# A change to a kernel

A Trainium2 kernel in raw Bass. Each change is traced through the code before it is run; then its result is given, and at the end why.

## The inputs

From the reference program:

~~~python
D_MODEL = 1024
BATCH = 1
SEQ = 512
DEPTH = 1
GRID_W = 64
CTX_LEN = 256
EPS = 1e-6
N_MOD = 6
F32 = jnp.float32
GLA_HEADS = 4
GLA_DK = 128
GLA_DV = 256
GLA_QK = GLA_HEADS * GLA_DK
GLA_V = GLA_HEADS * GLA_DV
GLA_RANK = 16
GLA_TAU = 16.0
GLA_CHUNK = 64
FNET_GROUPS = 4
FNET_WIDTH = D_MODEL
FNET_GROUP_DIM = FNET_WIDTH // FNET_GROUPS
SSD_INNER = 2 * D_MODEL
SSD_HEADDIM = 64
SSD_HEADS = SSD_INNER // SSD_HEADDIM
SSD_GROUPS = 4
SSD_STATE = 128
SSD_CONV = 5
SSD_CONV_DIM = SSD_INNER + 2 * SSD_GROUPS * SSD_STATE
SSD_CHUNK = 64
N_EXPERTS = 16
N_EXPERT_GROUPS = 4
EXPERTS_PER_GROUP = N_EXPERTS // N_EXPERT_GROUPS
TOP_K = 2
D_FF_EXPERT = 512
PROJ_SIZES = (
    GLA_QK,
    GLA_QK,
    GLA_V,
    GLA_V,
    GLA_RANK,
    GLA_RANK,
    FNET_WIDTH,
    SSD_INNER,
    SSD_CONV_DIM,
    SSD_HEADS,
    SSD_HEADS,
    D_MODEL,
    D_MODEL,
    D_MODEL,
)
D_IN_PROJ = sum(PROJ_SIZES)
kernel_name = 'hybrid_gla_fnet_ssd_moe_diffusion_trunk'
~~~

The reference program's inputs, by name, type and shape:

~~~text
x: float32 [1, 512, 1024]
c: float32 [1, 1024]
ctx: float32 [1, 256, 1024]
c_ctx: float32 [1024]
ada_w: float32 [1, 1024, 6144]
ada_b: float32 [1, 6144]
norm1_g: float32 [1, 1024]
norm2_g: float32 [1, 1024]
w_in: float32 [1, 1024, 12384]
gla_a_w: float32 [1, 2, 16, 512]
gla_a_b: float32 [1, 2, 512]
gla_norm_g: float32 [1, 256]
gla_proj: float32 [1, 1024, 1024]
fnet_proj: float32 [1, 1024, 1024]
ssd_conv_w: float32 [1, 5, 3072]
ssd_conv_b: float32 [1, 3072]
ssd_dt_bias: float32 [1, 2, 32]
ssd_a_log: float32 [1, 2, 32]
ssd_d: float32 [1, 32]
ssd_norm_g: float32 [1, 2048]
ssd_proj: float32 [1, 2048, 1024]
w_out: float32 [1, 1024, 1024]
router_w: float32 [1024, 16]
router_b: float32 [16]
exp_w1: float32 [1, 16, 1024, 512]
exp_w3: float32 [1, 16, 1024, 512]
exp_w2: float32 [1, 16, 512, 1024]
final_g: float32 [1024]
~~~

## The kernel

This version passes the check below. Parts that the changes do not touch are left out, as marked.

~~~python
from contextlib import ExitStack
import numpy as np
import concourse.bass as bass
from concourse import mybir
F32 = mybir.dt.float32
BF16 = mybir.dt.bfloat16
I32 = mybir.dt.int32
ALU = mybir.AluOpType
ACT = mybir.ActivationFunctionType
AX = mybir.AxisListType
P = 128
D = 1024
T = 512
C = 256
NT = C + T
KD = D // P
TL = T // P
TC = C // P
TT = TL + TC
# ... lines 20 to 25 left out
SI, SHD, SH, SG, SN, SK = 2048, 64, 32, 4, 128, 5
HPG = SH // SG
GW = HPG * SHD
SGN = SG * SN
SCD = SI + 2 * SGN
NE, NG, EPG, FF = 16, 4, 4, 512
# ... lines 32 to 35 left out
FG = D // 4
BIG = 1e30
ROWS_A_TILE = 128
# ... lines 39 to 50 left out
def build(nc, a, out):
    with ExitStack() as ctx:
# ... lines 53 to 56 left out
        psum = ctx.enter_context(nc.psum_tensor("psum", [P, 8 * 512], F32))
        top = [0]
        def view(off, dims):
            n = int(np.prod(dims))
            v = arena[:, off:off + n]
            if len(dims) == 1:
                return v
            names = "abcde"[:len(dims)]
            return v.rearrange(f"p ({' '.join(names)}) -> p {' '.join(names)}", **dict(zip(names, dims)))
        def alloc(*dims):
            off = top[0]
            top[0] += int(np.prod(dims))
            top[0] += top[0] % 2
            assert top[0] <= W, top[0]
            return view(off, dims)
# ... lines 72 to 83 left out
        base = top[0]
        hT = alloc(KD, NT)
        phase_base = top[0]
# ... lines 87 to 95 left out
        xs = alloc(TT, D)
        pos = alloc(TL, D)
        junk = alloc(D)
        modrow = alloc(4 * 512)
        top[0] = phase_base
        dt = alloc(TT, 2 * SH)
        acs = alloc(TT, 2 * SH)
        eacs = alloc(TT, 2 * SH)
# ... lines 104 to 110 stand in the diff
        LAT = C + 6
        raw = [alloc(RAW) for _ in range(2)]
        cacc = alloc(RAW)
        xcT = alloc(NT)
# ... lines 115 to 117 left out
        xtok = alloc(TT, GW)
        xw = [alloc(GW) for _ in range(2)]
        xdt = alloc(TL, GW)
        yacc = alloc(TL, GW)
# ... lines 122 to 124 left out
        S = [alloc(GW) for _ in range(2)]
        vtmp = alloc(GW)
        sz = alloc(TL, GW)
# ... lines 128 to 131 left out
        top[0] = phase_base
        gateT = alloc(KD, T)
        mT = alloc(KD, T)
        gate_top = top[0]
        top[0] = gate_top
# ... lines 137 to 159 left out
        top[0] = gate_top
# ... lines 161 to 163 left out
        At = alloc(TL, D)
# ... lines 165 to 169 left out
        top[0] = base
        xr = alloc(TL, D)
        g1row = alloc(D)
        g2row = alloc(D)
        assert top[0] <= phase_base
        pos2 = view(phase_base, (TL, D))
        h2T = view(phase_base, (KD, T))
        top[0] = gate_top
        frow = alloc(D)
        yo = alloc(TL, D)
# ... lines 180 to 195 left out
        XT = alloc(KD, ROWS_A_TILE)
        sg = alloc(FF // P, ROWS_A_TILE)
        heT = alloc(FF // P, ROWS_A_TILE)
# ... lines 199 to 211 left out
        def S_(name):
            if name not in made:
                made[name] = sem(name)
            return made[name]
# ... lines 216 to 219 left out
        def bank(key):
            b, n, _ = place[key]
            return psum[:, b * 512:(b + n) * 512]
        def is_full(key):
            return full[place[key][0]], place[key][2] + 1
        def is_free(key):
            return free[place[key][0]], place[key][2] + 1
        def open_(pe, key, n=1, lo=0, hi=8):
            b = nxt.get((lo, hi), lo)
            if b + n > hi:
                b = lo
            nxt[(lo, hi)] = b + n if b + n < hi else lo
            for o in dict.fromkeys(owner[b:b + n]):
                if o is not None:
                    pe.wait_ge(*is_free(o))
            assert key not in place, key
            place[key] = (b, n, turn[b])
            turn[b] += 1
            owner[b:b + n] = [key] * n
            return bank(key)
# ... lines 240 to 256 left out
        ORDER = ([0, 1, 2, 3, 4, 5], [1, 0, 5, 4, 3, 2])
# ... lines 258 to 283 left out
        def _(pe):
            mmul = nc.tensor.matmul
# ... lines 286 to 385 left out
            def y_turn(g):
                pe.wait_ge(S_("yz_ready"), (g + 1) * TL)
                for m in range(4):
                    key = ("yT", g, m)
                    ps = open_(pe, key)
                    for c in range(TL):
                        ins = nc.tensor.transpose(ps[:, c * P:(c + 1) * P], yacc[:, c, m * P:(m + 1) * P], ident)
                    ins.then_inc(is_full(key)[0], 1)
            for g in range(SG):
                if g:
                    project_C(g)
                slot = full_strip(pe, w_in, X0 + g * GW)
                for m in range(4):
                    project_T(slot, m, hT, ("x", g, m), nctx=True)
                    strip_used(("x", g, m))
                    if m == 0:
                        pe.wait_ge(S_("BT_ready"), g + 1)
                        for half in range(2):
                            key = ("Btok", g, half)
                            ps = open_(pe, key)
                            for t in range(3):
                                tt = half * 3 + t
                                ins = nc.tensor.transpose(ps[:, t * P:(t + 1) * P], BT[:, tt * P:(tt + 1) * P], ident)
                            ins.then_inc(is_full(key)[0], 1)
                    if m == 1:
# ... lines 411 to 413 left out
                        for c in range(TL):
                            ins = mmul(ps[:, c * P:(c + 1) * P], BT[:, C + c * P:C + (c + 1) * P],
# ... lines 416 to 419 left out
                slot = full_strip(pe, w_in, Z0 + g * GW)
                z_done = [0]
                def z_part(n):
                    for q in range(z_done[0], z_done[0] + n):
# ... lines 424 to 427 left out
                        ins = mmul(bank(key)[:, :], hT[:, k, (TC + t) * P:(TC + t + 1) * P], slot[:, k, :],
# ... lines 429 to 435 left out
                def rows_of(d, h):
                    key = ("R", g, d, h)
                    ps = open_(pe, key, 1, 0, 2)
                    hh = g * HPG + h
                    pe.wait_ge(*is_free(("acsT", d)))
                    ins = mmul(ps[:, :], selb[0:3 * SH, hh:hh + 1].to_broadcast([3 * SH, P]),
                               rowsT[0:3 * SH, d, :], start=True, stop=True)
                    ins.then_inc(is_full(key)[0], 1)
                def state_step(d, i, lo, hi):
                    t = ORDER[d][i]
                    if i >= 2:
                        key = ("off", g, d, i)
                        ps = open_(pe, key, 1, lo, hi)
                        pe.wait_ge(*is_free(("kv", g, d, i - 1)))
                        ins = mmul(ps[:, :], CT[:, (t - TC) * P:(t - TC + 1) * P], S[(i - 1) % 2][:, :],
                                   start=True, stop=True)
                        ins.then_inc(is_full(key)[0], 1)
                    if i < 5:
# ... lines 454 to 456 left out
                        ins = mmul(ps[:, :], Btok[:, t, :], xw[i % 2][:, :], start=True, stop=True)
                        ins.then_inc(is_full(key)[0], 1)
                for i in range(6):
                    state_step(0, i, 4, 8)
                    z_part(Z_STATES[i])
# ... lines 462 to 468 stand in the diff
                        if h + 2 < HPG:
                            rows_of(d, h + 2)
                        if d == 0 and h < 6:
                            state_step(1, h, 2, 3)
                        pe.wait_ge(S_("M_ready"), n + 1)
                        for c in range(TL):
                            ins = mmul(yb[:, c * 512 + h * SHD:c * 512 + (h + 1) * SHD], mm[n % NM][:, c, :],
                                       xdt[:, c, h * SHD:(h + 1) * SHD], start=True, stop=True)
                        if h < HPG - 1:
# ... lines 478 to 490 left out
            for c in range(TL):
                ins = mmul(ps[:, c * P:(c + 1) * P], small[:, c:c + 1].to_broadcast([P, P]), ident,
# ... lines 493 to 503 left out
            for j in range(2):
                keys = [("pc", j * 4 + m) for m in range(4)]
                for kh in range(2):
                    slot = full_strip(pe, a["ssd_proj"][0], j * 512, 512, kh * D, D)
                    if kh == 0:
                        pss = [open_(pe, k) for k in keys]
                    for m in range(4):
                        for k in range(KD):
                            ins = mmul(pss[m][:, :], slot[:, k, m * P:(m + 1) * P], yT[:, kh * KD + k, :],
# ... lines 513 to 531 left out
            for d in range(2):
                key = ("lr", d)
                ps = open_(pe, key, 2)
                for c0, c1, o in ((C, NT, 0), (0, C, T)):
                    for k in range(KD):
                        ins = mmul(ps[0:GR, o:o + c1 - c0], wsmall[:, k, d * GR:(d + 1) * GR], hT[:, k, c0:c1],
# ... lines 538 to 645 left out
            for r in range(TL):
# ... lines 647 to 649 left out
                for g in range(4):
                    o = ps[:, g * FG:(g + 1) * FG]
                    for k in range(2):
                        ins = mmul(o, src[:, 2 * g + k, (r % 2) * P:(r % 2 + 1) * P], f[:, k, :],
                                   start=(k == 0), stop=(k == 1))
                        if r == 2 and k == 0:
                            for q in range(2):
                                mmul(ps[0:1, g * FG:(g + 1) * FG], uT[:, 2 * g + q, T // 2:T // 2 + 1], fC[:, q, :],
# ... lines 658 to 661 left out
            for m in range(KD):
                key = ("fy", m)
                ps = open_(pe, key)
                for r in range(TL):
                    ins = mmul(ps[:, :], At[:, r, m * P:(m + 1) * P], fT[:, r, :], start=(r == 0), stop=(r == TL - 1))
# ... lines 667 to 673 left out
            for m in range(32):
                ins = mmul(ps[:, m:m + 1], ada_acc[:, m // 4, m % 4 * P:(m % 4 + 1) * P], ones[:, 0:1],
# ... lines 676 to 678 left out
            for c, name in ((2, "g1"), (5, "g2")):
                for j in range(2):
                    key = (name, j)
                    ps = open_(pe, key)
                    for m in range(4):
                        ins = mmul(ps[:, m * P:(m + 1) * P],
                                   mod[:, c * KD + j * 4 + m, 0:1].to_broadcast([P, P]), ident, start=True, stop=True)
# ... lines 686 to 691 left out
            for k in range(KD):
# ... lines 693 to 695 left out
                for t in range(TL):
                    ins = nc.tensor.transpose(ps[:, t * P:(t + 1) * P], yo[:, t, k * P:(k + 1) * P], ident)
# ... lines 698 to 703 left out
            for t in range(TL):
                for k in range(KD):
                    ins = mmul(ps[:, t * NE:(t + 1) * NE], h2T[:, k, t * P:(t + 1) * P], rw[:, k, :],
# ... lines 707 to 710 left out
            for t in range(TL):
                for b in range(t):
                    mmul(ps[:, t * NE:(t + 1) * NE], ones, slot_of[:, b, :], start=(b == 0), stop=False)
                mmul(ps[:, t * NE:(t + 1) * NE], mask[0], slot_of[:, t, :], start=(t == 0), stop=True)
            for t in range(TL):
                ins = mmul(ps[:, TL * NE:(TL + 1) * NE], ones, slot_of[:, t, :], start=(t == 0), stop=(t == TL - 1))
            ins.then_inc(is_full(("rank",))[0], 1)
            R = ROWS_A_TILE
            psG = open_(pe, ("G",), 1, 0, 1)
            psU = open_(pe, ("U",), 1, 1, 2)
            psX = open_(pe, ("X",), 2, 2, 4)
            psD = open_(pe, ("D",), 2, 4, 6)
            def turn_x():
                for k in range(KD):
                    ins = nc.tensor.transpose(psX[:, k * R:(k + 1) * R], xrow[0:R, k * P:(k + 1) * P],
                                              ident[0:R, 0:R])
                ins.then_inc(S_("x_turned"), 1)
# ... lines 728 to 730 left out
            with pe.Fori(0, NE // 2) as pair:
                for par in range(2):
# ... lines 733 to 736 left out
                    pe.wait_ge(S_("w_in%d" % par), pair * 48 + 48)
                    pe.sem_inc(S_("pe_passed"), 1)
                    with pe.Fori(lo, hi) as j:
                        pe.wait_ge(S_("x_ready"), j + 1)
                        for m in range(FF // P):
                            for w, ps in ((w1, psG), (w3, psU)):
# ... lines 743 to 753 stand in the diff
                            for k in range(FF // P):
                                ins = mmul(psD[:, half * 512:(half + 1) * 512], heT[:, k, :],
                                           w2[:, k, half * 512:(half + 1) * 512],
                                           start=(k == 0), stop=(k == FF // P - 1))
                        ins.then_inc(S_("down_full"), 1)
        @block.sync
        def _(sp):
            sp.dma_start(col, a["cols"]).then_inc(S_("cols_in"), 16)
            for n, (pieces, _) in enumerate(strips):
                if n >= NS:
                    key = strips[n - NS][1]
                    if key[0] == "sem":
                        sp.wait_ge(S_(key[1]), key[2])
                    else:
                        sp.wait_ge(*is_full(key))
                for dst, src in pieces:
                    sp.dma_start(dst(ring[n % NS]), src).then_inc(strip_in[n % NS], 16)
                if n == 0:
                    sp.dma_start(row, a["rows"]).then_inc(S_("rows_in"), 16)
            sp.wait_ge(S_("phase_done"), ENG * 4)
            def weights(e, par, names, slots):
                for name, i in zip(names, slots):
                    src = a[name][0, e] if isinstance(e, int) else a[name][0, bass.ds(e, 1), :, :].rearrange("o r n -> (o r) n")
                    k = FF // P if name == "exp_w2" else KD
                    sp.dma_start(wmem[par][i].rearrange("p (k n) -> p k n", k=k),
                                 src.rearrange("(k p) n -> p k n", p=P)).then_inc(S_("w_in%d" % par), 16)
            weights(0, 0, ("exp_w1", "exp_w3", "exp_w2"), (0, 1, 2))
            for n in range(len(strips) - NS, len(strips)):
                sp.wait_ge(*is_full(strips[n][1]))
            weights(1, 1, ("exp_w1", "exp_w3", "exp_w2"), (0, 1, 2))
            sp.wait_ge(S_("tiles_known"), 1)
            with sp.Fori(1, NE // 2) as pair:
# ... lines 786 to 792 stand in the diff
            for i in range(TL // 2):
                for t, name in ((i, "out_ready"), (TL // 2 + i, "out_ready_act")):
                    sp.wait_ge(S_(name), i + 1)
                    sp.dma_start(out[0, t * P:(t + 1) * P, :], yo[:, t, :]).then_inc(S_("out_sent"), 16)
            sp.wait_ge(S_("out_sent"), 16 * TL)
        @block.scalar
        def _(act):
            run = nc.scalar.activation
            n_ = [0]
            def step(ins):
                n_[0] += 1
                ins.then_inc(S_("act_step"), 1)
                act.wait_ge(S_("act_step"), n_[0])
            act.dma_start(xs[:, 0:TC, :], a["ctx"][0].rearrange("(t p) d -> p t d", p=P)).then_inc(S_("ctx_in"), 16)
            for t in range(TL):
                act.dma_start(xs[:, TC + t, :], a["x"][0, t * P:(t + 1) * P, :]).then_inc(S_("x_in%d" % t), 16)
# ... lines 809 to 815 left out
            run(c_("c"), c_("c"), ACT.Silu).then_inc(S_("c_act"), 1)
# ... lines 817 to 856 left out
            run(eacs, acs, ACT.Exp).then_inc(S_("acs_exps"), 1)
# ... lines 858 to 871 left out
            for g in range(SG):
                def silu_conv(kind, m, rn):
                    act.wait_ge(S_("conv_done"), rn + 1)
                    if kind == "x":
                        blk = g * 4 + m
                        bias = c_("conv_b")[:, blk:blk + 1]
                        prev = ("xtok", g, m - 1, 1) if m else (("xtok", g - 1, 3, 1) if g else None)
                        if prev:
                            act.wait_ge(*is_full(prev))
                        run(xcT[:, 0:C], cacc[:, 0:C], ACT.Silu, bias=bias)
                        run(xcT[:, C:NT], cacc[:, C + 4:C + 4 + T], ACT.Silu, bias=bias).then_inc(S_("xc_ready"), 1)
                    elif kind == "B":
# ... lines 884 to 886 left out
                        run(BT[:, 0:C], cacc[:, 0:C], ACT.Silu, bias=bias)
                        run(BT[:, C:NT], cacc[:, C + 4:C + 4 + T], ACT.Silu, bias=bias).then_inc(S_("BT_ready"), 1)
                    else:
                        if g:
                            act.wait_ge(*is_full(("off", g - 1, 1, 5)))
                        run(CT, cacc[:, C + 4:C + 4 + T], ACT.Silu, bias=c_("conv_b")[:, 20 + g:21 + g]).then_inc(S_("CT_ready"), 1)
# ... lines 893 to 899 stand in the diff
                        act.wait_ge(*is_full(key))
                        ps = bank(key)
                        run(xtok[:, half * 3:half * 3 + 3, m * P:(m + 1) * P],
                                 ps[:, 0:3 * P].rearrange("p (t n) -> p t n", t=3), ACT.Copy).then_inc(is_free(key)[0], 1)
# ... lines 904 to 910 left out
                for m in range(4):
                    raw_evac(("x", g, m), g * 6 + 2 + m)
                    if m == 0:
                        for half in range(2):
                            key = ("Btok", g, half)
# ... lines 916 to 918 left out
                            run(Btok[:, half * 3:half * 3 + 3, :], bank(key)[:, 0:3 * P].rearrange("p (t n) -> p t n", t=3),
# ... lines 920 to 923 left out
                def z_silu(t):
# ... lines 925 to 928 left out
                    run(sz[:, t, :], bank(key)[:, :], ACT.Silu).then_inc(is_free(key)[0], 1)
                z_silu(0)
                xtok_evac(3)
                for d in range(2):
# ... lines 933 to 935 left out
                    for h in range(HPG):
                        n = (g * 2 + d) * HPG + h
                        act.wait_ge(*is_free(("R", g, d, h)))
# ... lines 939 to 941 left out
                for t in range(TL):
                    act.wait_ge(S_("yz_ready"), g * 4 + t + 1)
                    run(sz[:, t, :], yacc[:, t, :], ACT.Square, accum_out=ssq[:, t, g:g + 1]).then_inc(S_("yz_squared"), 1)
# ... lines 945 to 1018 left out
            for j in range(2):
                for t in range(TL):
# ... lines 1021 to 1025 left out
                    run(rbuf[i % 2][:, 0:512], ps[:, :], ACT.Silu).then_inc(is_free(("r", j, t))[0], 1)
# ... lines 1027 to 1048 left out
            act.dma_start(xr, a["x"][0].rearrange("(t p) d -> p t d", p=P)).then_inc(S_("xr_in"), 16)
            act.dma_start(pos2, a["pos"].rearrange("(t p) d -> p t d", p=P)).then_inc(S_("xr_in"), 16)
            act.dma_start(rw, a["router_w"].rearrange("(k p) e -> p k e", p=P)).then_inc(S_("rw_in"), 16)
            act.dma_start(frow, a["final_row"]).then_inc(S_("frow_in"), 16)
# ... lines 1053 to 1057 left out
            for t in range(TL):
# ... lines 1059 to 1061 left out
                ins = run(junk2, xr[:, t, :], ACT.Square, accum_out=small[:, t:t + 1])
# ... lines 1063 to 1067 left out
                ps = bank(("h2T", k))
                run(h2T[:, k, :], ps[:, :], ACT.Identity, scale=modA[:, 2, k:k + 1],
                         bias=mod[:, 3 * KD + k, 0:1]).then_inc(is_free(("h2T", k))[0], 1)
            act.wait_ge(*is_full(("route",)))
            ps = bank(("route",))
            run(score, ps[:, 0:TL * NE].rearrange("p (t e) -> p t e", t=TL), ACT.Sigmoid).then_inc(is_free(("route",))[0], 1)
            R = ROWS_A_TILE
            psG = bank(("G",))
# ... lines 1076 to 1083 stand in the diff
            for t in range(TL):
                act.wait_ge(S_("x2_ready"), t + 1)
                if t:
                    act.wait_ge(S_("x2_ss"), t)
                run(junk2, xr[:, t, :], ACT.Square, accum_out=small[:, 32 + t:33 + t]).then_inc(S_("x2_ss"), 1)
# ... lines 1089 to 1094 stand in the diff
        def _(dve):
            v = nc.vector
            n_ = [0]
            def step(ins):
                n_[0] += 1
                ins.then_inc(S_("dve_step"), 1)
                dve.wait_ge(S_("dve_step"), n_[0])
# ... lines 1102 to 1118 left out
            for t in range(TT):
                if t < TC:
                    dve.wait_ge(S_("ctx_in"), 16)
                    v.tensor_scalar(xs[:, t, 0:2], xs[:, t, 0:2], 1.0, None, ALU.mult).then_inc(S_("x_pos"), 1)
                else:
                    dve.wait_ge(S_("x_in%d" % (t - TC)), 32)
                    v.tensor_tensor(xs[:, t, :], xs[:, t, :], pos[:, t - TC, :], ALU.add).then_inc(S_("x_pos"), 1)
            rstd(small[:, 24:24 + TT], small[:, 0:TT], small[:, 8:8 + TT], small[:, 16:16 + TT], TT, D,
# ... lines 1127 to 1131 left out
            v.tensor_tensor(mod[:, 0:16, :], bank(key)[:, 0:32].rearrange("p (m j) -> p m j", j=2),
                            c_("ada_b")[:, 0:16].unsqueeze(2).to_broadcast([P, 16, 2]), ALU.add)\
# ... lines 1134 to 1151 left out
            v.tensor_tensor(x_, ps[:, 0:TT * 64].rearrange("p (t h) -> p t h", t=TT),
                                 r_("dt_bias").unsqueeze(1).to_broadcast([P, TT, 64]), ALU.add).then_inc(is_free(("dt",))[0], 1)
# ... lines 1154 to 1157 left out
            v.scalar_tensor_tensor(eacs, dt, -1.0, e_, ALU.add, ALU.subtract).then_inc(S_("dt_w"), 1)
            dve.wait_ge(S_("dt_ln"), 1)
            step(v.tensor_tensor(wend, wend, eacs, ALU.subtract))
            step(v.scalar_tensor_tensor(dt, x_, 0.0, wend, ALU.max, ALU.add))
            dve.wait_ge(S_("nega"), 1)
            v.scalar_tensor_tensor(tmpd[0], dt, -1.0, nega.unsqueeze(1).to_broadcast([P, TT, 64]),
# ... lines 1164 to 1172 left out
            lat = acs[:, TC:TT, :].rearrange("p t (d h) -> p t d h", d=2)
# ... lines 1174 to 1184 left out
            heads = lambda x: x.rearrange("p (h q) -> p h q", h=HPG)
# ... lines 1186 to 1209 left out
            for g in range(SG):
# ... lines 1211 to 1216 left out
                if g:
                    dve.wait_ge(S_("M_ready"), g * 2 * HPG)
                for d in range(2):
                    ins = v.tensor_tensor(cb[d], bank(key)[:, :].rearrange("p (c l) -> p c l", c=TL),
                                          mask[d].unsqueeze(1).to_broadcast([P, TL, P]), ALU.mult)
# ... lines 1222 to 1226 left out
                dve.wait_ge(S_("y_started"), g + 1)
                def state_step(d, i):
                    t = ORDER[d][i]
                    hs = d * SH + g * HPG
                    per_head = lambda q: q[:, t, hs:hs + HPG].unsqueeze(2).to_broadcast([P, HPG, SHD])
# ... lines 1232 to 1242 stand in the diff
                        if i == 0:
                            ins = v.tensor_copy(S[0], bank(key)[:, :])
                        else:
                            step(v.tensor_tensor(heads(vtmp), heads(S[(i - 1) % 2]), per_head(eend), ALU.mult))
                            ins = v.tensor_tensor(S[i % 2], vtmp, bank(key)[:, :], ALU.add)
                        ins.then_inc(is_free(key)[0], 1)
                        dve.wait_ge(*is_free(key))
                def exponents(d, h):
                    n = (g * 2 + d) * HPG + h
                    at = d * SH + g * HPG + h
                    key = ("R", g, d, h)
                    dve.wait_ge(*is_full(key))
                    if n >= NM:
                        o = n - NM
                        if o % HPG == HPG - 1:
                            dve.wait_ge(*is_full(("y", o // HPG // 2, o // HPG % 2)))
                        else:
                            dve.wait_ge(S_("M_used"), o // HPG * (HPG - 1) + o % HPG + 1)
                    for c in range(TL):
                        ins = v.tensor_scalar(mm[n % NM][:, c, :], bank(key)[:, c * P:(c + 1) * P],
                                              acs[:, TC + c, at:at + 1], 0.0, ALU.subtract, ALU.min)
# ... lines 1264 to 1266 left out
                for d in range(2):
                    exponents(d, 0)
                    for h in range(HPG):
                        if h + 1 < HPG:
                            exponents(d, h + 1)
                        if d == 0 and h < 6:
# ... lines 1273 to 1278 stand in the diff
                            step(ins)
                    ins.then_inc(is_free(key)[0], 1)
                    dve.wait_ge(*is_free(key))
                for t in range(TL):
                    dve.wait_ge(*is_free(("z", g, t)))
                    v.tensor_tensor(yacc[:, t, :], yacc[:, t, :], sz[:, t, :], ALU.mult).then_inc(S_("yz_ready"), 1)
            dve.wait_ge(S_("yz_squared"), SG * TL)
            step(v.tensor_reduce(small[:, 0:TL], ssq, AX.X, ALU.add))
# ... lines 1287 to 1301 left out
            def decays(n, i):
# ... lines 1303 to 1322 left out
                else:
                    ref = pc[:, :, P // 2:P // 2 + 1]
                    step(v.tensor_tensor(dd, pc[:, :, 1:P + 1] if d == 0 else pc[:, :, 0:P],
                                         ref.to_broadcast([P, TT, P]), ALU.subtract))
# ... lines 1327 to 1329 left out
            for h in range(GH):
                for d in range(2):
# ... lines 1332 to 1344 left out
                    v.tensor_tensor(sc, ps[:, :].rearrange("p (c l) -> p c l", c=TL),
                                         mask[d].unsqueeze(1).to_broadcast([P, TL, P]), ALU.mult).then_inc(is_free(key)[0], 1)
# ... lines 1347 to 1429 left out
            for j in range(2):
                for t in range(TL):
# ... lines 1432 to 1435 left out
                    v.tensor_tensor(yo[:, t, sl], ps[:, :], g1row[:, sl], ALU.mult).then_inc(is_free(key)[0], 1)
                    dve.wait_ge(*is_free(key))
                    v.tensor_tensor(xr[:, t, sl], xr[:, t, sl], yo[:, t, sl], ALU.add).then_inc(S_("x1_ready"), 1)
            rstd(small[:, 24:24 + TL], small[:, 0:TL], small[:, 8:8 + TL], small[:, 16:16 + TL], TL, D,
                 "x1_ss", TL, "x1_var", "x1_std")
            dve.wait_ge(S_("x1_ready"), 2 * TL)
            for t in range(TL):
                v.tensor_scalar(yo[:, t, :], xr[:, t, :], small[:, 24 + t:25 + t], None, ALU.mult).then_inc(S_("x1_normed"), 1)
            dve.wait_ge(*is_free(("route",)))
            step(v.tensor_tensor(sel, score, r_("router_b").unsqueeze(1).to_broadcast([P, TL, NE]), ALU.add))
            G = TL * NG
            q = sel.rearrange("p t (g e) -> p (t g) e", g=NG)
            f = lambda x, i: x.rearrange("p t (i g) -> p i (t g)", i=NG)[:, i, :]
            fl = lambda x, i: x.rearrange("p t e -> p (t e)")[:, i * G:(i + 1) * G]
# ... lines 1450 to 1458 left out
            def first_max(dst, src, weights, n, red, tmp):
                step(v.tensor_reduce(red, src, AX.X, ALU.max))
                step(v.tensor_tensor(tmp, src, red.unsqueeze(2).to_broadcast([P, TL, n]), ALU.is_equal))
                step(v.tensor_tensor(tmp, tmp, weights.unsqueeze(1).to_broadcast([P, TL, n]), ALU.mult))
                step(v.tensor_reduce(red, tmp, AX.X, ALU.max))
                step(v.tensor_tensor(dst, tmp, red.unsqueeze(2).to_broadcast([P, TL, n]), ALU.is_equal))
# ... lines 1465 to 1469 left out
            step(v.tensor_tensor(ra.rearrange("p t (g e) -> p (t g) e", g=NG), q,
                                 fl(rb, 3).unsqueeze(2).to_broadcast([P, G, EPG]), ALU.add))
# ... lines 1472 to 1475 left out
            for i in range(2):
                step(v.tensor_tensor(ra, oh[i], score, ALU.mult))
                step(v.tensor_reduce(share[:, i, :], ra, AX.X, ALU.add))
# ... lines 1479 to 1485 left out
            step(v.tensor_tensor(over, cnt.unsqueeze(2).to_broadcast([P, NE, T // ROWS_A_TILE - 1]),
                                 r_("filled_tiles").unsqueeze(1).to_broadcast([P, NE, T // ROWS_A_TILE - 1]), ALU.is_gt))
            step(v.tensor_reduce(ntile, over, AX.X, ALU.add))
# ... lines 1489 to 1493 left out
            v.tensor_tensor(slot_of, ps[:, 0:TL * NE].rearrange("p (t e) -> p t e", t=TL),
                            cnt.unsqueeze(1).to_broadcast([P, TL, NE]), ALU.add).then_inc(is_free(("rank",))[0], 1)
            dve.wait_ge(*is_free(("rank",)))
            for i in range(2):
                step(v.tensor_tensor(ra, oh[i], slot_of, ALU.mult))
                step(v.tensor_reduce(small[:, 56:56 + TL], ra, AX.X, ALU.add))
                v.tensor_copy(xidx[:, i * TL:(i + 1) * TL], small[:, 56:56 + TL]).then_inc(S_("slots_known"), 1)
                dve.wait_ge(S_("slots_known"), i + 1)
            R = ROWS_A_TILE
            psU, psX, psD = bank(("U",)), bank(("X",)), bank(("D",))
            dve.wait_ge(S_("x1_ss"), TL)
            v.memset(ysb, 0.0).then_inc(S_("y_ready"), 1)
            A2 = modA[:, 2, :].unsqueeze(2).to_broadcast([P, KD, R])
            B2 = mod[:, 3 * KD:4 * KD, 0].unsqueeze(2).to_broadcast([P, KD, R])
            def modulate_x(n):
                dve.wait_ge(S_("x_turned"), n)
                v.tensor_tensor(XT, psX[:, :].rearrange("p (k r) -> p k r", r=R), A2, ALU.mult).then_inc(S_("x_scaled"), 1)
                dve.wait_ge(S_("x_scaled"), n)
                v.tensor_tensor(XT, XT, B2, ALU.add).then_inc(S_("x_ready"), 1)
# ... lines 1513 to 1536 stand in the diff
        def _(pool):
            R = ROWS_A_TILE
            pool.wait_ge(S_("zeros_made"), 1)
            pool.dma_start(slots.rearrange("(n p) d -> p n d", p=P),
                           zeros.unsqueeze(1).to_broadcast([P, XTILES * R // P, D])).then_inc(S_("x_zeroed"), 16)
            g_ = nc.gpsimd
            heads = lambda x: x.rearrange("p (h q) -> p h q", h=HPG)
            pool.wait_ge(S_("rows_in"), 16)
            pool.wait_ge(S_("steps_ready"), 1)
            for g in range(SG):
                for m in range(4):
                    pool.wait_ge(*is_free(("xtok", g, m, 1)))
                dsk = r_("ssd_d")[:, g * HPG:(g + 1) * HPG].unsqueeze(2).to_broadcast([P, HPG, SHD])
                def make_xw(d, i):
                    if i >= 2:
                        pool.wait_ge(*is_full(("kv", g, d, i - 2)))
                    elif g or d:
                        pool.wait_ge(*is_full(("kv", g if d else g - 1, 1 - d, 4)))
                    t = ORDER[d][i]
                    hs = d * SH + g * HPG
# ... lines 1557 to 1571 stand in the diff
                    pool.wait_ge(*is_full(("yT", g - 1, 3)))
                    pool.wait_ge(S_("yz_squared"), g * 4)
# ... lines 1574 to 1594 stand in the diff
            for i in range(2):
                for t in range(TL):
                    pool.indirect_dma_start(slots[:, :],
                                            bass.IndirectOffsetOnAxis(xidx[:, i * TL + t:i * TL + t + 1], 0),
                                            yo[:, t, :], None).then_inc(S_("x_sent"), 16)
            pool.wait_ge(S_("x_sent"), 16 * 2 * TL)
            pool.wait_ge(S_("x1_ss"), TL)
            pool.dma_start(xrow[0:R, :], slots[0:R, :]).then_inc(S_("xrow_in"), 16)
            pool.wait_ge(S_("y_ready"), 1)
            pool.dma_start(slots[0:R, :], ysb[0:R, :]).then_inc(S_("y_sent"), 16)
            pool.wait_ge(S_("x_turned"), 1)
            pool.dma_start(xrow[0:R, :], slots[R:2 * R, :]).then_inc(S_("xrow_in"), 16)
            n = pool.value_load(first_tile_i[0:1, NE:NE + 1], min_val=1, max_val=XTILES - 2)
            with pool.Fori(0, n) as j:
                pool.wait_ge(S_("x_turned"), j + 2)
                pool.dma_start(xrow[0:R, :], slots[bass.ds(j * R + 2 * R, R), :]).then_inc(S_("xrow_in"), 16)
                pool.wait_ge(S_("y_ready"), j + 2)
                pool.dma_start(slots[bass.ds(j * R, R), :], ysb[0:R, :]).then_inc(S_("y_sent"), 16)
            pool.wait_ge(S_("y_sent"), n * 16 + 16)
            pool.sem_inc(S_("pool_passed"), 1)
            for t in range(TL):
                for i in range(2):
# ... lines 1617 to 1622 stand in the diff
    quarter = D // 4
    freqs = np.exp(-np.log(10000.0) * np.arange(quarter, dtype=np.float32) / quarter).astype(np.float32)
    ar = (t // GRID_W).astype(np.float32)[:, None] * freqs
    ac = (t % GRID_W).astype(np.float32)[:, None] * freqs
# ... lines 1627 to 1644 left out
def kernel(**inputs):
# ... lines 1646 to 1651 left out
    both = np.stack([v["c"][0].reshape(KD, P), v["c_ctx"].reshape(KD, P)], axis=1).reshape(2 * KD, P).T
# ... lines 1653 to 1659 left out
    arrays = {"cols": cols, "rows": np.broadcast_to(rows, (P, NROW)), "final_row": np.broadcast_to(v["final_g"], (P, D))}
# ... lines 1661 to 1668 left out
    out = nc.dram_tensor("out_d", (1, T, D), F32, kind="ExternalOutput").ap()
# ... lines 1670 to 1672 left out
~~~

## The check

Each version is built for the chip and then run in the instruction-level simulator with its race detector on. The run must end, and the outputs must be finite and agree with the reference within bounds. A version can fail by a data race, a semaphore race, a deadlock, NaN or inf, wrong values, a read of memory that it has not written, or a refusal by the build. The simulator fills memory that was never written with NaN and refuses most reads of bytes that still belong to an earlier tile.

## Change 1, to the kernel above

~~~diff
--- before.py
+++ after.py
@@ -104,7 +104,9 @@
         wend = alloc(TT, 2 * SH)
         eend = alloc(TT, 2 * SH)
         nega = alloc(2 * SH)
+        tmpd_off = top[0]
         tmpd = [alloc(TT, 2 * SH) for _ in range(2)]
+        yoff = view(tmpd_off, (GW,))
         acs3 = alloc(TL * 2 * 3 * SH // 2).bitcast(BF16).rearrange("p (t d s h) -> p t d s h", t=TL, d=2, s=3)
         rowsT = alloc(2 * T // 2).bitcast(BF16).rearrange("p (d t) -> p d t", d=2)
         RAW = C + T + 8
@@ -462,7 +464,7 @@
                 for d in range(2):
                     rows_of(d, 0)
                     rows_of(d, 1)
-                    pe.wait_ge(S_("xdt_ready"), g * 2 + d + 1)
+                    pe.wait_ge(S_("xdt_ready"), (g * 2 + d + 1) * TL)
                     yb = open_(pe, ("y", g, d), 4, 4, 8)
                     for h in range(HPG):
                         n = (g * 2 + d) * HPG + h
@@ -743,11 +745,12 @@
                                 for k in range(KD):
                                     ins = mmul(ps[:, m * R:(m + 1) * R], w[:, k, m * P:(m + 1) * P], XT[:, k, :],
                                                start=(k == 0), stop=(k == KD - 1))
-                        ins.then_inc(S_("up_full"), 1)
+                            if m % 2:
+                                ins.then_inc(S_("up_full"), 1)
                         pe.wait_ge(S_("xrow_in"), j * 16 + 32)
                         pe.sem_inc(S_("pe_passed"), 1)
                         turn_x()
-                        pe.wait_ge(S_("he_ready"), j + 1)
+                        pe.wait_ge(S_("he_ready"), j * 2 + 2)
                         pe.wait_ge(S_("y_ready"), j + 1)
                         pe.sem_inc(S_("pe_passed"), 1)
                         for half in range(2):
@@ -786,7 +789,7 @@
                 for par in range(2):
                     e = pair * 2 + par
                     used = sp.value_load(first_tile_i[0:1, bass.ds(e - 1, 1)], min_val=1, max_val=XTILES)
-                    sp.wait_ge(S_("up_full"), used)
+                    sp.wait_ge(S_("up_full"), used * 2)
                     weights(e, par, ("exp_w1", "exp_w3"), (0, 1))
                     sp.wait_ge(S_("down_full"), used)
                     weights(e, par, ("exp_w2",), (2,))
@@ -893,7 +896,7 @@
                 def xtok_evac(m):
                     if g:
                         act.wait_ge(S_("xw_ready"), g * 10)
-                        act.wait_ge(S_("xdt_ready"), g * 2)
+                        act.wait_ge(S_("xdt_ready"), g * 2 * TL)
                         act.wait_ge(S_("y_started"), g)
                     for half in range(2):
                         key = ("xtok", g, m, half)
@@ -1076,8 +1079,11 @@
             act.wait_ge(S_("tiles_known"), 1)
             n = act.value_load(first_tile_i[0:1, NE:NE + 1], min_val=1, max_val=XTILES)
             with act.Fori(0, n) as j:
-                act.wait_ge(S_("up_full"), j + 1)
-                run(sg, psG[:, :].rearrange("p (m r) -> p m r", r=R), ACT.Silu).then_inc(S_("g_ready"), 1)
+                for half in range(2):
+                    act.wait_ge(S_("up_full"), j * 2 + (half + 1))
+                    run(sg[:, 2 * half:2 * half + 2, :],
+                        psG[:, half * 2 * R:(half + 1) * 2 * R].rearrange("p (m r) -> p m r", r=R),
+                        ACT.Silu).then_inc(S_("g_ready"), 1)
             for t in range(TL):
                 act.wait_ge(S_("y_back%d" % t), 32)
                 run(yo[:, t, :], yback[:, t, :], ACT.Copy, scale=share[:, 0, t:t + 1]).then_inc(S_("y_scaled"), 1)
@@ -1089,6 +1095,7 @@
             act.wait_ge(S_("x2_var"), 1)
             run(small[:, 48:48 + TL], small[:, 40:40 + TL], ACT.Sqrt).then_inc(S_("x2_std"), 1)
             act.wait_ge(S_("x2_rstd"), 1)
+            act.wait_ge(S_("x2_rowed"), TL)
             for t in range(TL // 2, TL):
                 run(yo[:, t, :], yo[:, t, :], ACT.Copy, scale=small[:, 24 + t:25 + t]).then_inc(S_("out_ready_act"), 1)
         @block.vector
@@ -1232,11 +1239,10 @@
                     if i >= 2:
                         key = ("off", g, d, i)
                         dve.wait_ge(*is_full(key))
-                        c = t - TC
-                        v.tensor_tensor(heads(vtmp), heads(bank(key)[:, :]), per_head(eacs), ALU.mult)\
+                        if (g or d or i > 2):
+                            dve.wait_ge(S_("off_added"), (g * 2 + d) * 4 + i - 2)
+                        v.tensor_tensor(heads(yoff), heads(bank(key)[:, :]), per_head(eacs), ALU.mult)\
                             .then_inc(is_free(key)[0], 1)
-                        dve.wait_ge(*is_free(key))
-                        step(v.tensor_tensor(yacc[:, c, :], yacc[:, c, :], vtmp, ALU.add))
                     if i < 5:
                         key = ("kv", g, d, i)
                         dve.wait_ge(*is_full(key))
@@ -1273,6 +1279,7 @@
                             state_step(1, h)
                     key = ("y", g, d)
                     dve.wait_ge(*is_full(key))
+                    dve.wait_ge(S_("off_added"), (g + 1) * 8)
                     for c in range(TL):
                         ins = v.tensor_tensor(yacc[:, c, :], yacc[:, c, :], bank(key)[:, c * 512:(c + 1) * 512], ALU.add)
                         if c < TL - 1:
@@ -1513,24 +1520,24 @@
             modulate_x(1)
             n = dve.value_load(first_tile_i[0:1, NE:NE + 1], min_val=1, max_val=XTILES)
             with dve.Fori(0, n) as j:
-                dve.wait_ge(S_("g_ready"), j + 1)
-                v.tensor_tensor(heT, sg, psU[:, :].rearrange("p (m r) -> p m r", r=R), ALU.mult)\
-                    .then_inc(S_("he_ready"), 1)
+                for half in range(2):
+                    dve.wait_ge(S_("g_ready"), j * 2 + (half + 1))
+                    v.tensor_tensor(heT[:, 2 * half:2 * half + 2, :], sg[:, 2 * half:2 * half + 2, :],
+                                    psU[:, half * 2 * R:(half + 1) * 2 * R].rearrange("p (m r) -> p m r", r=R),
+                                    ALU.mult).then_inc(S_("he_ready"), 1)
                 modulate_x(j + 2)
                 dve.wait_ge(S_("down_full"), j + 1)
                 dve.wait_ge(S_("y_sent"), j * 16 + 16)
                 v.tensor_copy(ysb[0:R, :], psD[:, :]).then_inc(S_("y_ready"), 1)
-            dve.wait_ge(S_("frow_in"), 16)
             for t in range(TL):
                 dve.wait_ge(S_("y_scaled"), t + 1)
                 step(v.scalar_tensor_tensor(yo[:, t, :], yback[:, TL + t, :], share[:, 1, t:t + 1], yo[:, t, :],
                                             ALU.mult, ALU.add))
                 step(v.tensor_tensor(yo[:, t, :], yo[:, t, :], g2row, ALU.mult))
                 v.tensor_tensor(xr[:, t, :], xr[:, t, :], yo[:, t, :], ALU.add).then_inc(S_("x2_ready"), 1)
-                dve.wait_ge(S_("x2_ready"), t + 1)
-                step(v.tensor_tensor(yo[:, t, :], xr[:, t, :], frow, ALU.mult))
             rstd(small[:, 24:24 + TL], small[:, 32:32 + TL], small[:, 40:40 + TL], small[:, 48:48 + TL], TL, D,
                  "x2_ss", TL, "x2_var", "x2_std")
+            dve.wait_ge(S_("x2_rowed"), 2)
             v.tensor_scalar(yo[:, 0, :], yo[:, 0, :], small[:, 24:25], None, ALU.mult).then_inc(S_("out_ready"), 1)
             v.tensor_scalar(yo[:, 1, :], yo[:, 1, :], small[:, 25:26], None, ALU.mult).then_inc(S_("out_ready"), 1)
         @block.gpsimd
@@ -1557,15 +1564,18 @@
                     g_.tensor_tensor(heads(xw[i % 2]), heads(xtok[:, t, :]),
                                      wend[:, t, hs:hs + HPG].unsqueeze(2).to_broadcast([P, HPG, SHD]),
                                      ALU.mult).then_inc(S_("xw_ready"), 1)
-                def make_xdt(d):
+                def make_xdt(d, chunks):
                     if g or d:
                         pool.wait_ge(*is_full(("y", g if d else g - 1, 1 - d)))
                     hs = d * SH + g * HPG
-                    for c in range(TL):
-                        ins = g_.tensor_tensor(heads(xdt[:, c, :]), heads(xtok[:, TC + c, :]),
-                                               dt[:, TC + c, hs:hs + HPG].unsqueeze(2).to_broadcast([P, HPG, SHD]),
-                                               ALU.mult)
-                    ins.then_inc(S_("xdt_ready"), 1)
+                    for c in chunks:
+                        g_.tensor_tensor(heads(xdt[:, c, :]), heads(xtok[:, TC + c, :]),
+                                         dt[:, TC + c, hs:hs + HPG].unsqueeze(2).to_broadcast([P, HPG, SHD]),
+                                         ALU.mult).then_inc(S_("xdt_ready"), 1)
+                def add_off(d, i):
+                    c = ORDER[d][i] - TC
+                    pool.wait_ge(*is_free(("off", g, d, i)))
+                    g_.tensor_tensor(yacc[:, c, :], yacc[:, c, :], yoff, ALU.add).then_inc(S_("off_added"), 1)
                 make_xw(0, 0)
                 make_xw(0, 1)
                 if g:
@@ -1574,21 +1584,31 @@
                 for c in range(TL):
                     ins = g_.tensor_tensor(heads(yacc[:, c, :]), heads(xtok[:, TC + c, :]), dsk, ALU.mult)
                 ins.then_inc(S_("y_started"), 1)
-                for i in range(2, 5):
-                    make_xw(0, i)
-                make_xdt(0)
+                pool.wait_ge(S_("y_started"), g + 1)
+                make_xw(0, 2)
+                make_xw(0, 3)
+                add_off(0, 2)
+                make_xw(0, 4)
+                make_xdt(0, (0, 1))
+                add_off(0, 3)
+                make_xdt(0, (2, 3))
+                add_off(0, 4)
                 make_xw(1, 0)
+                add_off(0, 5)
                 make_xw(1, 1)
+                pool.wait_ge(S_("off_added"), g * 8 + 4)
                 pool.wait_ge(*is_free(("CB", g)))
                 for d in range(2):
                     if d:
-                        make_xdt(1)
+                        make_xdt(1, range(TL))
                     for h in range(HPG):
                         n = (g * 2 + d) * HPG + h
                         pool.wait_ge(S_("decay_ready"), n + 1)
                         g_.tensor_tensor(mm[n % NM], mm[n % NM], cb[d], ALU.mult).then_inc(S_("M_ready"), 1)
                         if d == 0 and h + 2 < 5:
                             make_xw(1, h + 2)
+                        if d == 0 and 1 <= h < 5:
+                            add_off(1, h + 1)
             pool.wait_ge(S_("x_zeroed"), 16)
             pool.wait_ge(S_("slots_known"), 2)
             pool.wait_ge(S_("x1_normed"), TL)
@@ -1617,6 +1637,10 @@
                     pool.indirect_dma_start(yback[:, i * TL + t, :], None, slots[:, :],
                                             bass.IndirectOffsetOnAxis(xidx[:, i * TL + t:i * TL + t + 1], 0))\
                         .then_inc(S_("y_back%d" % t), 16)
+            pool.wait_ge(S_("frow_in"), 16)
+            for t in range(TL):
+                pool.wait_ge(S_("x2_ready"), t + 1)
+                g_.tensor_tensor(yo[:, t, :], xr[:, t, :], frow, ALU.mult).then_inc(S_("x2_rowed"), 1)
             pool.wait_ge(S_("xrow_in"), n * 16 + 32)
 def grid_positions():
     t = np.arange(T)
~~~

### Trace

1. Hunks in order.
 - `yoff` is a 512-element view over `tmpd`.
 - The PE wait on `xdt_ready` now counts chunks (x TL).
 - `up_full` is raised twice per tile (after m=1 and m=3), and PE waits for `he_ready` at j*2+2.
 - SP waits for `used * 2`.
 - `xtok_evac` waits for `g * 2 * TL`.
 - ACT does Silu in two halves of `psG`, and gains a wait on `x2_rowed`.
 - DVE writes `yoff` instead of `vtmp` and no longer adds into `yacc`. It gains waits on `off_added`.
 - DVE multiplies two halves of `psU` into `heT`. It loses the `frow` multiply and its `frow_in` wait, and gains a wait on `x2_rowed`.
 - Pool gets chunked `make_xdt`, `add_off`, a reordered schedule and a final `frow` multiply.

2. Size of `yoff`. Each `tmpd` is 6*64 = 384 elements, an even number, so the two lie contiguously over 768 elements. `view(tmpd_off, (GW,))` takes 512 of them, all inside. The first write to `yoff` is DVE's state step (0,0,2), behind `off` full, whose matmul follows the state chain. The readers of `tmpd` are largely in left-out lines. The printed write of `tmpd[0]` is on DVE, far earlier in its queue, in the preparation of `acs`. Nothing printed conflicts.

3. Does one `yoff` buffer survive the handoff? DVE writes it and increments `is_free(off)`. Pool waits for that, adds, and increments `off_added`. Before the next write DVE waits for `(g*2+d)*4 + i-2`.
 - g=0,d=0: i=2 has no wait, i=3 waits 1, i=5 waits 3.
 - g=0,d=1: i=2 waits 4, i=5 waits 7.
 - g=3,d=1,i=5 waits 31.
 Each value equals the number of adds that precede. The write-after-read hazard closes on that line.

4. `yacc`. Pool initialises it, then `pool.wait_ge(S_("y_started"), g + 1)` precedes the adds. The four adds of d=0 touch different chunks, and before d=1 touches them again Pool waits for `off_added >= g*8+4`. DVE adds y only after `(g + 1) * 8`. That includes all d=1 adds, which Pool issues at h=1..4 of d=0, so the count is reachable before DVE finishes d=0.

5. Is there a cycle in the new Pool order? `add_off(0,2)` needs PE's off(0,2), which needs kv(0,1) freed, which needs xw(0,1): already made. `make_xw(0,4)` needs kv(0,2), fed by the earlier xw(0,2). `add_off(0,4)` needs kv(0,3), fed by xw(0,3). `make_xw(1,0)` needs kv(0,4), fed by xw(0,4).
 In d=0, h=1, Pool raises `M_ready` for h=1 and then blocks on off(1,2). PE can finish h=1 with that `M_ready`, enter h=2 and issue off(1,2). DVE at h=2 first does `exponents(0,3)`, whose R was issued at PE's h=1. NM is not printed, but even with NM=2 the slot awaited is that of h=1, which PE has used. At h=4, off(1,5) comes in PE's h=5, after `M_ready` of h=4, which Pool has already raised. No cycle.

6. `xdt_ready` counts. Pool raises 4 per direction. PE at g=0,d=0 waits 4, and at g=3,d=1 waits 32 = 4*8. `xtok_evac` at g=1 waits 8, all of group 0. These agree.

7. `up_full` numbers. Tile 0 gives 1 and 2. ACT waits `j*2+1` and `j*2+2`, SP waits twice the tile count, and PE waits 2 for `he_ready`. The numbers agree. `sg` and `heT` for tile j+1 are written only after PE has passed `he_ready` for tile j and issued its down matmuls before the next up matmuls. The Trainium skill's TensorE page states that matmuls complete in program order, so the first `up_full` of tile j+1 implies that the reads of `heT` are over.

8. What does the first half overlap in PSUM? `psG = open_(pe, ("G",), 1, 0, 1)` is one bank, bank 0. `psU` is bank 1. With R=128 the four m blocks occupy columns 0-127, 128-255, 256-383 and 384-511 of that one bank. After m=1 the last U matmul raises `up_full` to 1 on tile 0. PE has no wait between m=1 and m=2: the next instruction writes `psG` columns 256:384. On that same increment ACT runs Silu on `psG[:, 0:256]`, all 128 partitions, bank 0.

9. Is anything ordering these two? PE's next wait is on `xrow_in`, after m=3. ACT's wait is only `j*2+1`. So 8 matmuls of m=2 into bank 0, 8 into bank 1, and those of m=3 are free to run while ACT reads bank 0. The bytes are disjoint (0:256 against 256:512), yet bank and quadrants are the same. The Trainium skill's PSUM page says that two engines on one bank and quadrant at once collide even at disjoint columns, that hardware neither arbitrates nor stalls, and that it raises `PSUM_COLLISION` with wrong reads.

10. DVE has the same exposure: after `g_ready` 1 it reads `psU[:, 0:256]` in bank 1, while PE may be writing columns 256:512 there for m=2 or m=3. Before the change the single `up_full` came after m=3, so both banks were quiet when read. The `start=True` of m=2 clears only accumulate bits, not data, so the values of the finished half would hold apart from the collision.

11. Tail. DVE's last write to `xr` for chunk t raises `x2_ready`. Pool waits t+1, and also `frow_in`, before overwriting `yo[t]`. DVE's read of `yo[t]` was in the instruction that raised `x2_ready`. DVE scales chunks 0 and 1 after `x2_rowed` 2, and ACT scales 2 and 3 after 4. Pool operands are all SBUF (`yo`, `xr`, `frow`; `yacc`, `yoff`), which is legal for GpSimd. The final `xrow_in` wait does not feed these.

12. Weighing. The state-scan handoff, the schedule, the counts and the tail close. What remains is the half-tile overlap in the expert loop: ACT on bank 0 and DVE on bank 1 while PE still writes the same banks, with no ordering wait. It arises on the first tile. The forecast is a PSUM bank conflict reported as a race. The doubt is whether the detector judges by bank or only by bytes.

Verdict before the run: it fails with a data race (chance of passing: 34 in 100).

### Result

The version failed with a data race.

~~~text
PsumBankConflict: PSUM bank conflict (core 0): Activation READ(psum) and the earlier PE WRITE(psum) both use PSUM bank 0, partitions 0-31, and nothing orders them: the earlier instruction is PE instruction #2573 and engine Activation is only synchronized with PE instructions through #2565.
Prior Instruction I-3718 :  PE Matmult out=[dt.float32@psum_set+256:[[4096, 128], [1, 128]]] in=[dt.float32@arena_set+36462:[[53100, 128], [1, 128]], dt.float32@arena_set+42478:[[53100, 128], [1, 128]]] start_tensor_calc=False stop_tensor_calc=True tile_size=(128, 128) tile_position=(0, 0) 
Current Instruction I-5154 : ACT Activation wait:S[up_full]>=R[Activation_tmp_5151] out=[dt.float32@arena_set+36590:[[53100, 128], [1, 256]]] in=[dt.float32@psum_set:[[4096, 128], [1, 256]], 0, 1, 0] func=ActivationFunctionType.Silu  update:S[g_ready]++1
~~~

## Trying a fix

Steps 8 and 9 found this, step 10 its twin on `psU`: ACT I-5154 reads bank 0 columns 0-255, synchronized through PE #2565, against #2573's m=2 write at `psum_set+256`. Halves need separate banks; waiting before m=2 would discard the intended overlap.

~~~diff
--- before.py
+++ after.py
@@ -719,6 +719,6 @@
             ins.then_inc(is_full(("rank",))[0], 1)
             R = ROWS_A_TILE
-            psG = open_(pe, ("G",), 1, 0, 1)
-            psU = open_(pe, ("U",), 1, 1, 2)
+            psG = open_(pe, ("G",), 2, 0, 2)
+            psU = open_(pe, ("U",), 2, 6, 8)
             psX = open_(pe, ("X",), 2, 2, 4)
             psD = open_(pe, ("D",), 2, 4, 6)
@@ -744,5 +744,6 @@
                             for w, ps in ((w1, psG), (w3, psU)):
                                 for k in range(KD):
-                                    ins = mmul(ps[:, m * R:(m + 1) * R], w[:, k, m * P:(m + 1) * P], XT[:, k, :],
+                                    at = m // 2 * 512 + m % 2 * R
+                                    ins = mmul(ps[:, at:at + R], w[:, k, m * P:(m + 1) * P], XT[:, k, :],
                                                start=(k == 0), stop=(k == KD - 1))
                             if m % 2:
@@ -1083,5 +1084,5 @@
                     act.wait_ge(S_("up_full"), j * 2 + (half + 1))
                     run(sg[:, 2 * half:2 * half + 2, :],
-                        psG[:, half * 2 * R:(half + 1) * 2 * R].rearrange("p (m r) -> p m r", r=R),
+                        psG[:, half * 512:half * 512 + 2 * R].rearrange("p (m r) -> p m r", r=R),
                         ACT.Silu).then_inc(S_("g_ready"), 1)
             for t in range(TL):
@@ -1524,5 +1525,5 @@
                     dve.wait_ge(S_("g_ready"), j * 2 + (half + 1))
                     v.tensor_tensor(heT[:, 2 * half:2 * half + 2, :], sg[:, 2 * half:2 * half + 2, :],
-                                    psU[:, half * 2 * R:(half + 1) * 2 * R].rearrange("p (m r) -> p m r", r=R),
+                                    psU[:, half * 512:half * 512 + 2 * R].rearrange("p (m r) -> p m r", r=R),
                                     ALU.mult).then_inc(S_("he_ready"), 1)
                 modulate_x(j + 2)
~~~

G halves take banks 0 and 1, U halves banks 6 and 7, so a half is read while PE writes other banks. The next tile reuses them after `he_ready` reaches `j * 2 + 2`, which follows both ACT reads and both DVE reads. X and D keep banks 2 to 5. The new risk is an earlier owner of bank 6 or 7 that is never freed, or a left-out use of them; both look unlikely. A fault later in the tail could still appear. Chance of passing: 87 in 100.

The patched version passed the check.

The run confirms the cure in the simulator, not on a chip, and bears out the forecast's view that an unfreed owner or a left-out use of bank 6 or 7 was unlikely; that rested partly on left-out lines. The patch adds no wait inside the expert loop and keeps the half-tile overlap; it spends two more PSUM banks, and `open_` may wait once for the earlier owners of banks 6 and 7. It covers `psU` as well. No run tested that hunk alone, so it is not proven by itself.

## Why change 1 failed

The rule that decides the case comes from the message and the Trainium skill's PSUM page: unordered accesses by two engines to one bank and quadrant conflict, whatever the columns. Before the change the one `up_full` per tile followed m=3, so both banks were quiet when read.

A chip would be harmed if the accesses overlap, which is likely since PE continues at once: the page measured `PSUM_COLLISION` and wrong reads even at disjoint columns.

The trace in hindsight. Steps 8 and 9 decided it, and both hold. Recounted: 384 and 768 elements in step 2; 1, 3, 4, 7 and 31 in step 3; 4, 8 and 32 in step 6. Step 1's "no longer adds into `yacc`" holds only for the off terms, since DVE still adds y there, as step 4 says. The result settles step 12's doubt: the check judges by bank, not by bytes. Step 10's second place is real by the same rule, and the patched version separates it too. The closures of steps 3 to 7 and 11 agree with the pass, since the patch leaves their counts and waits alone. Step 2 rested partly on left-out lines for other readers of `tmpd`; step 5 took `NM`, which is not printed, to be at least 2.

To carry over. When a completion signal is split so that a reader may start on half of a PSUM tile, check whether PE's next matmuls, before a wait that orders them after that read, write the same bank and quadrants. Disjoint columns do not separate them.
